# A change to a kernel

A Trainium2 kernel in raw Bass. Each change is traced through the code before it is run; then its result is given, and at the end why.

## The inputs

From the reference program:

~~~python
D_MODEL = 1024
BATCH = 1
SEQ = 512
DEPTH = 1
DEC_BATCH = 1
DEC_SEQ = 512
PAST_LEN = 128
GRID_W = 64
N_MIXERS = 3
EPS = 1e-6
NA_HEADS = 16
NA_HEAD_DIM = D_MODEL // NA_HEADS
NA_MAX_KH = 8
NA_KW = 16
POOL_WINDOWS = (2, 4, 8, 16)
POOL_GROUPS = 4
POOL_GROUP_DIM = D_MODEL // POOL_GROUPS
GLA_HEADS = 4
GLA_DK = D_MODEL // 2
GLA_DV = D_MODEL
GLA_HEAD_K = GLA_DK // GLA_HEADS
GLA_HEAD_V = GLA_DV // GLA_HEADS
GLA_GATE_RANK = 16
GLA_GATE_TAU = 16.0
GLA_CHUNK = 64
GLA_IN_WIDTH = 2 * GLA_DK + 2 * GLA_DV + 2 * GLA_GATE_RANK
N_EXPERTS = 16
EC_CAPACITY = 2
D_EXPERT = 2048
kernel_name = 'hybrid_bidir_encoder_na_pool_gla_ec'
_drawn_inputs = setup_inputs
def setup_inputs(seed: int = 0) -> dict:
    key = jax.random.key(seed)
    ks = jax.random.split(key, 24)
    n_a, n_b, n_c = _mixer_counts()
    nrm = jax.random.normal
    f32 = jnp.float32
    return {
        'x_prompt': nrm(ks[0], (BATCH, SEQ, D_MODEL), f32),
        'x_sample': nrm(ks[1], (DEC_BATCH, DEC_SEQ, D_MODEL), f32),
        'norm_mix_g': 1.0 + 0.02 * nrm(ks[2], (DEPTH, D_MODEL), f32),
        'norm_ffn_g': 1.0 + 0.02 * nrm(ks[3], (DEPTH, D_MODEL), f32),
        'final_norm_g': 1.0 + 0.02 * nrm(ks[4], (D_MODEL,), f32),
        'na_w_qkv': nrm(ks[5], (n_a, D_MODEL, 3 * D_MODEL), f32) * D_MODEL ** -0.5,
        'na_rpb': 0.02 * nrm(ks[6], (n_a, NA_HEADS, 2 * NA_MAX_KH - 1, 2 * NA_KW - 1), f32),
        'na_w_o': nrm(ks[7], (n_a, D_MODEL, D_MODEL), f32) * D_MODEL ** -0.5,
        'pool_w': nrm(ks[8], (n_b, POOL_GROUPS, POOL_GROUP_DIM, POOL_GROUP_DIM), f32) * POOL_GROUP_DIM ** -0.5,
        'pool_scale': 1.0 + 0.02 * nrm(ks[9], (n_b, D_MODEL), f32),
        'gla_w_in': nrm(ks[10], (n_c, D_MODEL, GLA_IN_WIDTH), f32) * D_MODEL ** -0.5,
        'gla_w_gate_f': nrm(ks[11], (n_c, GLA_GATE_RANK, GLA_DK), f32) * GLA_GATE_RANK ** -0.5,
        'gla_b_gate_f': 0.1 * nrm(ks[12], (n_c, GLA_DK), f32),
        'gla_w_gate_b': nrm(ks[13], (n_c, GLA_GATE_RANK, GLA_DK), f32) * GLA_GATE_RANK ** -0.5,
        'gla_b_gate_b': 0.1 * nrm(ks[14], (n_c, GLA_DK), f32),
        'gla_norm_g': 1.0 + 0.02 * nrm(ks[15], (n_c, GLA_DV), f32),
        'gla_w_o': nrm(ks[16], (n_c, GLA_DV, D_MODEL), f32) * GLA_DV ** -0.5,
        'router_w': nrm(ks[17], (DEPTH, D_MODEL, N_EXPERTS), f32) * D_MODEL ** -0.5,
        'moe_w_gate': nrm(ks[18], (DEPTH, N_EXPERTS, D_MODEL, D_EXPERT), f32) * D_MODEL ** -0.5,
        'moe_w_up': nrm(ks[19], (DEPTH, N_EXPERTS, D_MODEL, D_EXPERT), f32) * D_MODEL ** -0.5,
        'moe_w_down': nrm(ks[20], (DEPTH, N_EXPERTS, D_EXPERT, D_MODEL), f32) * D_EXPERT ** -0.5,
    }
def setup_inputs(seed=0):
    import zlib
    import numpy as np
    out = dict(_drawn_inputs(seed))
    spreads = {}
    factors = {'norm_mix_g': 5.91, 'norm_ffn_g': 3.479, 'final_norm_g': 2.87, 'na_rpb': 7.863}
    for name, (base, spread) in spreads.items():
        noise = np.random.default_rng([zlib.crc32(name.encode()), seed]).standard_normal(out[name].shape)
        drawn = base * np.exp(spread * noise) if base else spread * noise
        out[name] = __import__('jax').numpy.asarray(drawn.astype(out[name].dtype))
    for name, factor in factors.items():
        out[name] = (out[name] * factor).astype(out[name].dtype)
    return out
~~~

## The kernel

This version passes the check below. Parts that the changes do not touch are left out, as marked.

~~~python
import numpy as np
import concourse.bass as bass
from concourse import mybir
from contextlib import ExitStack
F32 = mybir.dt.float32
F32R = mybir.dt.float32r
U32 = mybir.dt.uint32
ALU = mybir.AluOpType
ACT = mybir.ActivationFunctionType
AX = mybir.AxisListType
P = 128
D = 1024
T = 512
TRUNKS = 2
# ... lines 15 to 18 left out
HEADS = 16
HD = D // HEADS
E = 16
CAP = 2 * T // E
# ... lines 23 to 28 left out
WIN = 2 * P
WIN_COL = [min(max(QCOLS * i - KW // 2, 0), GRID_W - WIN // ROWS) for i in range(TILES)]
KIND = [0, 1, 1, 2]
PAIRED = 2
HALF_TILES = TILES // 2
# ... lines 34 to 36 left out
GC = GROUP * HD
RAW_SLOTS = 8
SLOTS = 4
PAIR = 2048
# ... lines 41 to 48 left out
O_JOBS = [(f"o{n}", b) for n, b in enumerate((5, 0, 1, 5, 0, 1, 5, 0))]
QK_JOBS = [("q0", 5), ("k0", 0), ("q1", 1), ("k1", 5)]
V_JOBS = [("v0", 0), ("v1", 1), ("v2", 0), ("v3", 1)]
STAGES = {
    "pre": QK_JOBS,
    "first": [*V_JOBS, *QK_JOBS],
    "second": [*W_JOBS, *QK_JOBS],
    "third": [*V_JOBS, *W_JOBS_THIRD, *QK_JOBS],
    "last": [*W_JOBS, *O_JOBS],
}
GROUP_STAGES = ("first", "second", "third", "last")
PAIRS = [("q", 0), ("k", 0), ("v", 0), ("v", 1), ("q", 1), ("k", 1), ("w", 0), ("q", 2), ("k", 2), ("v", 2), ("v", 3),
         ("w", 1), ("q", 3), ("k", 3), ("w", 2), ("w", 3)]
FRONT_PAIRS = TRUNKS * len(PAIRS)
ROUTER_BANKS = (2, 6)
SPLIT_ORDER = [*range(KC // 2, KC), *range(KC // 2)]
PIECES = 2 * TILES
IDLE_BANK = 2
Q_PARTS = 4
K_PARTS = 2
RSTD_BANKS = (6, 6)
FIRST_K_BANK = 4
K_BANK = 5
PAIR_BANKS = (6, 2)
def stage_name(g):
    return GROUP_STAGES[g]
def pair_number(b, what, g):
    if g >= GROUPS:
        b, g = b + 1, g - GROUPS
    return len(PAIRS) * b + PAIRS.index((what, g))
def slot_of(what, g):
    return PAIRS.index((what, g)) % SLOTS
def b_last(b, kind):
    return b + 1 < TRUNKS or kind != "last"
def jobs_before(b, g, bank):
    counts = [sum(k == bank for _, k in STAGES[n]) for n in ("pre", *GROUP_STAGES)]
    return b * sum(counts) + (0 if g is None else sum(counts[:g + 1]))
def turn(b, g, job):
    jobs = STAGES["pre" if g is None else stage_name(g)]
    at = [n for n, _ in jobs].index(job)
    bank = jobs[at][1]
    return bank, jobs_before(b, g, bank) + sum(k == bank for _, k in jobs[:at])
AHEAD = 3
FIN_TILES = TRUNKS * TILES
FIN_SQUARE = 1
WHOLE_PAIRS = (14, 15)
HT_AFTER = 6
QUARTER = 32
QUARTERS = P // QUARTER
PART_AT = P
LISTS = 2 * TRUNKS * E
PICK_STEPS = 3 * (CAP // 8) - 1
SCALED_TILES = (FIN_TILES - 2, FIN_TILES - 1)
SQUARE_ORDER = (0, *range(FIN_SQUARE + 1, TILES), *SCALED_TILES, *range(TILES, SCALED_TILES[0]))
LAST_BEST = (2 + PICK_STEPS + 2 + 4) + 2 + PICK_STEPS - 1
EARLY_BANK = 1
THIRD_SLOTS = (2, 3)
THIRD_KC = 4
FIRST_SPLIT = 4
# ... lines 108 to 113 stand in the diff
def encoder_kernel(nc, x, x_t, g_mix, g_ffn_col, g_ffn, g_fin, w_qkv, bias, w_o, router_w, w_gate, w_up, w_down, identity, y):
    h_dram = nc.dram_tensor("h_rows", [TRUNKS * T, D], F32).ap()
    u_dram = nc.dram_tensor("u_rows", [TRUNKS * T, D], F32).ap()
    wqkv_v = w_qkv.rearrange("(k p) n -> p k n", p=P)
    wo_v = w_o.rearrange("(k p) n -> p k n", p=P)
    with ExitStack() as ctx:
        def sb(name, shape, dt=F32):
            return ctx.enter_context(nc.sbuf_tensor(name, shape, dt))
        def sem(name):
            return ctx.enter_context(nc.semaphore(name))
        ident = sb("ident", [P, P])
        rw = sb("rw", [P, KC, QUARTER])
        adder = sb("adder", [P, E])
        aff = sb("aff", [P, TILES, 2, TRUNKS * E])
        lg = sb("lg", [P, TILES, E])
        g_col = sb("g_col", [P, KC])
        gf_col = sb("gf_col", [P, KC])
        ssq = sb("ssq", [P, 28 + PIECES])
        var = sb("var", [P, 28])
        sdev = sb("sdev", [P, 28])
        rstd = sb("rstd", [P, 28])
        newt = sb("newt", [P, 3, 28])
        mx = sb("mx", [P, 2, TILES])
        nmx = sb("nmx", [P, 2, TILES])
        psum_row = sb("psum_row", [P, 2, TILES])
        rinv = sb("rinv", [P, 2, TILES])
        lstat = sb("lstat", [P, TRUNKS, 3, TILES])
        with ExitStack() as attended:
            piece = attended.enter_context(nc.sbuf_tensor("piece", [P, D // 2], F32))
        topv = sb("topv", [LISTS, CAP])
        topi = sb("topi", [LISTS, CAP], U32)
        topt_all = sb("topt", [P, 3, CAP], U32)
        gv_all = sb("gv", [P, 2, CAP])
        gi = sb("gi", [LISTS, 2, CAP])
        topt, gv = topt_all[0:LISTS, :, :], gv_all[0:LISTS, :, :]
        pick = topt_all[:, :, 0:TRUNKS * E].bitcast(F32)
        lows = topt_all[:, 0:2, TRUNKS * E:CAP].bitcast(F32)
        part_lg = gv_all[:, :, :].rearrange("p a s -> p (a s)")
        gate_w = sb("gate_w", [P, E])
        rows = sb("rows", [P, E], U32)
        first_rows_at = sb("first_rows_at", [CAP, 1], U32)
        def sb_line(name, shape, dt=F32):
            return ctx.enter_context(nc.sbuf_tensor(name, shape, dt, align_bytes=LINE))
        with ExitStack() as front:
            ut_high = front.enter_context(nc.sbuf_tensor("ut_high", [P, KC * T], F32R, align_bytes=LINE))
            ut_rest = front.enter_context(nc.sbuf_tensor("ut_rest", [P, KC * T], F32R, align_bytes=LINE))
        xt_high, xt_rest = sb_line("xt_high", [P, D], F32R), sb_line("xt_rest", [P, D], F32R)
        ht_high, ht_rest = sb_line("ht_high", [P, D], F32R), sb_line("ht_rest", [P, D], F32R)
        raw_more = sb_line("raw_more", [P, 2, PAIR])
        raw = sb_line("raw", [P, SLOTS, PAIR])
        with ExitStack() as shares:
            third = shares.enter_context(nc.sbuf_tensor("third", [P, 2 * SLOTS, PAIR], F32, align_bytes=LINE))
        w_high = sb_line("w_high", [P, SLOTS, PAIR], F32R)
        w_rest = sb_line("w_rest", [P, SLOTS, PAIR], F32R)
        xh = sb_line("xh", [P, TILES, D])
        arena = sb_line("arena", [P, TILES, D])
        early = sb_line("early", [P, TILES * D])
        v_all = sb_line("v", [P, SHARED, TILES, GC])
        v = v_all[:, 0, :, :]
        grow = sb_line("grow", [P, D])
        with ExitStack() as attention:
            bias_sb = attention.enter_context(nc.sbuf_tensor("bias_sb", [P, 2, 3, WIN], F32, align_bytes=LINE))
# ... lines 176 to 185 left out
        bias_of = (bias_sb, early[:, 4 * T:4 * T + PAIRED * 3 * WIN].rearrange("p (a c k) -> p a c k", a=PAIRED, c=3))
# ... lines 187 to 190 left out
        lists_at = 4 * T + PAIRED * 3 * WIN
# ... lines 192 to 208 left out
        ps = ctx.enter_context(nc.psum_tensor("ps", [P, 8 * BANK], F32))
        def bank(b, n=1):
            return ps[:, b * BANK:(b + n) * BANK]
# ... lines 212 to 222 left out
        bias_in = [sem(f"bias_in{s}") for s in range(2)]
        xe_in = [sem(f"xe_in{i}") for i in range(TILES)]
        next_xt_in = [sem(f"next_xt_in{n}") for n in range(2)]
        piece_in, piece_done = sem("piece_in"), sem("piece_done")
        xh_in = sem("xh_in")
        grow_in = sem("grow_in")
        full = {k: sem(f"full{k}") for k in (0, 1, 5)}
        free = {k: sem(f"free{k}") for k in (0, 1, 5)}
        raw_in = [sem(f"raw_in{j}") for j in range(RAW_SLOTS)]
        voff_in = sem("voff_in")
        h_out = sem("h_out")
        u_out = sem("u_out")
        gathered = sem("gathered")
        scattered = sem("scattered")
        ys_free = sem("ys_free")
        h_in = [sem(f"h_in{n}") for n in range(FIN_TILES // 2)]
        whole_done = sem("whole_done")
        y_out = sem("y_out")
        high_done = sem("high_done")
        rest_done = sem("rest_done")
        rest_half = sem("rest_half")
        zeros_done = sem("zeros_done")
        pair_used = sem("pair_used")
        ssq_xa, ssq_xd = sem("ssq_xa"), sem("ssq_xd")
        ssq_f = sem("ssq_f")
        rstd_x = sem("rstd_x")
        rstd_f = sem("rstd_f")
        ssq_h = sem("ssq_h")
        rstd_done = sem("rstd_done")
        var_done = sem("var_done")
        sdev_done = sem("sdev_done")
        norm_step = sem("norm_step")
        scaled = sem("scaled")
        rows_scaled = sem("rows_scaled")
        uth_done = sem("uth_done")
        utr_done = sem("utr_done")
        s_mm = sem("s_mm")
        max_done = sem("max_done")
        nmx_done = sem("nmx_done")
        exp_done = sem("exp_done")
        pt_mm = sem("pt_mm")
        pt_act, pt_dve = sem("pt_act"), sem("pt_dve")
        pv_mm = sem("pv_mm")
        rinv_done = sem("rinv_done")
        norm_done = sem("norm_done")
        ot_done = sem("ot_done")
        oth_done = sem("oth_done")
        rt_mm = sem("rt_mm")
        rt_act, rt_dve = sem("rt_act"), sem("rt_dve")
        rt_used = sem("rt_used")
        part_mm, part_done = sem("part_mm"), sem("part_done")
        rw_done = sem("rw_done")
        lg_step = sem("lg_step")
        lexp_done = sem("lexp_done")
        aff_done = sem("aff_done")
        afft_mm = sem("afft_mm")
        top_step = sem("top_step")
        top_done = sem("top_done")
        route_mm = sem("route_mm")
        route_done = sem("route_done")
        first_done = sem("first_done")
        gate_done = sem("gate_done")
        early_in = sem("early_in")
        early_scaled = sem("early_scaled")
        early_mm = sem("early_mm")
        early_xt_done = sem("early_xt_done")
        early_done = sem("early_done")
        early_silu = sem("early_silu")
        first_half = sem("first_half")
        home_in = [sem(f"home_in{i}") for i in range(SLOTS)]
        third_in = [sem(f"third_in{m}") for m in range(2)]
        third_early, third_used = sem("third_early"), sem("third_used")
        third_silu_done, third_hid_done = sem("third_silu_done"), sem("third_hid_done")
        half_silu, half_hid = sem("half_silu"), sem("half_hid")
        first_xt_done = sem("first_xt_done")
        xt_mm, xth_done, xtr_done = sem("xt_mm"), sem("xth_done"), sem("xtr_done")
        silu_done, hid_done = sem("silu_done"), sem("hid_done")
        ht_mm, hth_done, htr_done = sem("ht_mm"), sem("hth_done"), sem("htr_done")
        last_in = sem("last_in")
        y_last = sem("y_last")
        ssq_d = sem("ssq_d")
        ssq_l = sem("ssq_l")
        rstd_l = sem("rstd_l")
        last_done = sem("last_done")
        h_done = sem("h_done")
        first_half_down = sem("first_half_down")
        last_step = sem("last_step")
        g_copied = sem("g_copied")
        weighted = sem("weighted")
        fin_act = sem("fin_act")
        ys_done = sem("ys_done")
        fin_done = sem("fin_done")
        final_g = bank(0, 2)
        block = ctx.enter_context(nc.Block())
        def ordered(table, h):
            n = TRUNKS * E
            lists = table[h * n:(h + 1) * n, :] if h == 0 else table[h * n:(h + 1) * n, ::-1]
            return lists.rearrange("e (a s) -> e a s", a=1).broadcast_to([n, 2, CAP])
        def body_q(e, i):
            return FRONT_Q + GU_PAIRS // SLOTS + (2 * (GU_PAIRS + D_PAIRS) // SLOTS) * e + i // SLOTS
        def body_turn(e, i):
            return GU_PAIRS // RAW_SLOTS + (2 * (GU_PAIRS + D_PAIRS) // RAW_SLOTS) * e + i // RAW_SLOTS
        def pairs_before(e):
            return SLOTS * (body_q(e, 0) - FRONT_Q)
        def wait_full(eng, b, g, job):
            bank, before = turn(b, g, job)
            eng.wait_ge(full[bank], before + 1)
            return bank
        def wait_copied(eng, b, g, job):
            bank, before = turn(b, g, job)
            eng.wait_ge(free[bank], before + 1)
        ot_last = [ut_high[:, n * 2 * T:(n + 1) * 2 * T].rearrange("p (f t) -> p f t", f=2) for n in range(2)]
        def ot_of(g):
            return ot_last if stage_name(g) == "last" else (ot_high, ot_rest)
        def head_count(b, g):
            return HEADS * b + GROUP * g
        @block.sync
        def _(sp):
            def load(q, j, src):
                if not (isinstance(q, int) and q == 0):
                    sp.wait_ge(rest_done, SLOTS * (q - 1) + j + 1)
                sp.dma_start(raw[:, j, :].rearrange("p (k n) -> p k n", k=src.shape[1]), src).then_inc(raw_in[j], 16)
            def gate_up_rows(e, h, jj):
                rows_ = (w_gate, w_up)[jj % 2][bass.ds(e * D + (jj // 2) * 2 * P, 2 * P), h * HALF:(h + 1) * HALF]
                return rows_.rearrange("(k p) n -> p k n", p=P)
            def down_rows(e, h, jj):
                return w_down[bass.ds(e * F + h * HALF + jj * 2 * P, 2 * P), :].rearrange("(k p) n -> p k n", p=P)
            def load_pair(e, i, src):
                sp.wait_ge(rest_done, SLOTS * (body_q(e, i) - RAW_SLOTS // SLOTS) + i % SLOTS + 1)
# ... lines 352 to 397 left out
            def load_bias(b, g, p):
# ... lines 399 to 402 left out
                if b or g:
                    sp.wait_ge(max_done, TILES * (head_count(b, g) - GROUP + PAIRED * (p + 1)))
                if p and g == 0:
                    sp.wait_ge(utr_done, KC * (b + 1))
                h = GROUP * g + PAIRED * p
                sp.dma_start(bias_of[p].rearrange("p a c k -> p a (c k)"),
                             bias[h * P:(h + PAIRED) * P, :].rearrange("(a p) k -> p a k", p=P)).then_inc(bias_in[p], 16)
            def load_part(slot, part, parts, what, done):
                at, of = slice(part * PAIR // parts, (part + 1) * PAIR // parts), slice(part * KC // parts, (part + 1) * KC // parts)
# ... lines 412 to 488 left out
        def _(pool):
# ... lines 490 to 497 left out
            for b in range(TRUNKS):
# ... lines 499 to 502 left out
                if b + 1 < TRUNKS:
                    pool.wait_ge(s_mm, HEADS * (b + 1))
                    pool.wait_ge(max_done, TILES * HEADS * (b + 1))
                    for n in range(2):
                        half = slice((1 - n) * KC // 2, (2 - n) * KC // 2)
# ... lines 508 to 512 left out
                if b + 1 == TRUNKS:
                    pool.wait_ge(route_done, 1)
                    pool.wait_ge(max_done, TILES * (head_count(b, GROUPS - 1) + PAIRED))
# ... lines 516 to 564 left out
        def _(act):
            def high(q, j):
                act.wait_ge(raw_in[j], 16 * (q + 1))
                nc.scalar.copy(w_high[:, j, :], raw[:, j, :]).then_inc(high_done, 1)
# ... lines 569 to 573 left out
            def root(c):
                act.wait_ge(var_done, c + 2)
                cols = slice(TILES * c, TILES * (c + 1) if c < 3 * TRUNKS else TILES * c + 1)
# ... lines 577 to 590 left out
            def shift_v(b, g):
                wait_copied(act, b, g, "v2")
                wait_copied(act, b, g, "v3")
                act.dma_start(v_off_all[0:HD, :, :, :], v_all[HD:P, :, 0:TILES - 1, :]).then_inc(voff_in, 16)
                act.dma_start(v_off_all[HD:P, :, :, :], v_all[0:HD, :, 1:TILES, :]).then_inc(voff_in, 16)
            def split_ot(A, g, p):
                act.wait_ge(pv_mm, A + PAIRED * (p + 1))
# ... lines 598 to 621 left out
            def first_high(slot, part, parts, ready, done):
                at = slice(part * PAIR // parts, (part + 1) * PAIR // parts)
                act.wait_ge(ready, 16)
                nc.scalar.copy(w_high[:, slot, at], raw[:, slot, at]).then_inc(done, 1)
# ... lines 626 to 744 left out
            for kc in range(KC):
                if kc % 2 == 0:
                    part = kc // 2
                    first_high(0, part, Q_PARTS, wq_in[part] if part < Q_PARTS - 1 else raw_in[0],
                               q_high if part < Q_PARTS - 1 else high_done)
# ... lines 750 to 754 left out
            first_high(1, 1, K_PARTS, raw_in[1], high_done)
# ... lines 756 to 824 left out
            def highs(e, lo, hi):
                for i in range(lo, hi):
                    q, before = (FRONT_Q + i // SLOTS, 0) if e is None else (body_q(e, i), body_turn(e, i))
# ... lines 828 to 832 left out
                    if split_first:
                        act.wait_ge(home_in[i - FIRST_SPLIT], 16)
                    else:
                        act.wait_ge(raw_in[i % RAW_SLOTS], 16 * ((FRONT_Q if i % RAW_SLOTS < SLOTS else 0) + before))
                    src = homes[i - FIRST_SPLIT] if split_first else raws[i % RAW_SLOTS]
                    nc.scalar.copy(w_high[:, i % SLOTS, :], src).then_inc(high_done, 1)
            nc.scalar.preload_act_table(ACT.Silu)
            act.sem_inc(high_done, GU_PAIRS + FIRST_SPLIT)
# ... lines 841 to 873 left out
            act.wait_ge(gate_done, TRUNKS)
# ... lines 875 to 913 left out
        def _(dve):
            def rest(q, j, r=None, first=None):
                dve.wait_ge(high_done, SLOTS * q + j + 1)
                src = homes[first] if first is not None else raws[j if r is None else r]
                nc.vector.tensor_tensor(w_rest[:, j, :], src, w_high[:, j, :].bitcast(F32), ALU.subtract).then_inc(rest_done, 1)
            def half_rest_of(q, j, half):
                at = slice(half * PAIR // 2, (half + 1) * PAIR // 2)
                dve.wait_ge(high_done, SLOTS * q + j + 1)
                return nc.vector.tensor_tensor(w_rest[:, j, at], raw[:, j, at], w_high[:, j, at].bitcast(F32), ALU.subtract)
            def first_over_rms(lo):
                cols, n = slice(lo, lo + 2), 2 * lo
# ... lines 925 to 937 left out
            def mean_square(c):
                cols = slice(TILES * c, TILES * (c + 1) if c < 3 * TRUNKS else TILES * c + 1)
# ... lines 940 to 950 left out
            def one_over_rms(c, mean_done=False):
                if not mean_done:
                    mean_square(c)
                cols = slice(TILES * c, TILES * (c + 1) if c < 3 * TRUNKS else TILES * c + 1)
# ... lines 955 to 970 left out
            def biased(A, b, g, hh):
# ... lines 972 to 975 left out
                for i in range(TILES):
                    a, tile = i // HALF_TILES, HALF_TILES * half + i % HALF_TILES
                    nc.vector.tensor_tensor_reduce(out=scores[hh % 2][:, i, :], in0=bank(PAIR_BANKS[hh % 2], 2)[:, i * WIN:(i + 1) * WIN],
# ... lines 979 to 996 left out
            def copy_q(b, g, m):
                k = wait_full(dve, b, g, f"q{m}")
                dve.wait_ge(rstd_t_done, b + 1)
                nc.vector.scalar_tensor_tensor(out=qt[:, m, :], in0=bank(k), scalar=HD ** -0.5, in1=rstd_t,
# ... lines 1001 to 1005 left out
            def add_out(b, g, what, lo, hi):
                for n in range(lo, hi):
                    k = wait_full(dve, b, g, f"{what}{n}")
                    part = xh[:, n // 2, (n % 2) * BANK:(n % 2 + 1) * BANK]
                    nc.vector.tensor_tensor(part, bank(k), part, ALU.add).then_inc(free[k], 1)
# ... lines 1011 to 1027 left out
            def first_rest(slot, part, parts, ready, count, done):
                at = slice(part * PAIR // parts, (part + 1) * PAIR // parts)
                dve.wait_ge(ready, count)
                nc.vector.tensor_tensor(w_rest[:, slot, at], raw[:, slot, at], w_high[:, slot, at].bitcast(F32), ALU.subtract).then_inc(done, 1)
# ... lines 1032 to 1060 left out
                    best_eight(0, 0)
                copy_pt(A, 0)
                copy_pt(A, 1)
                if picking:
                    for k in range(1, 6):
                        best_eight(0, k)
                rest_pair(b, "w", 0)
                rest_pair(b, "q", 2)
                copy_q(b, g, 0)
                copy_k(b, g, 0)
                split_ot(b, g, 0)
                biased(A, b, g, 2)
                biased(A, b, g, 3)
                normalise_rows(A, 2)
                normalise_rows(A, 3)
                copy_q(b, g, 1)
                copy_pt(A, 2)
                copy_pt(A, 3)
                if picking:
                    best_eight(0, 6)
                    best_eight(0, 7)
                split_ot(b, g, 1)
            def second_group(b):
                g, A = 1, head_count(b, 1)
                biased(A, b, g, 0)
                biased(A, b, g, 1)
                copy_last_k(b, g)
                add_out(b, g, "w", 0, 1)
                normalise_rows(A, 0)
                add_out(b, g, "w", 1, 3)
                normalise_rows(A, 1)
                add_out(b, g, "w", 3, 5)
                copy_pt(A, 0)
                copy_pt(A, 1)
                add_out(b, g, "w", 5, 7)
                rest_pair(b, "k", 2)
                add_out(b, g, "w", 7, 8)
                split_ot(b, g, 0)
                biased(A, b, g, 2)
                biased(A, b, g, 3)
                rest_pair(b, "v", 2)
                normalise_rows(A, 2)
                normalise_rows(A, 3)
                copy_q(b, g, 0)
                rest_pair(b, "v", 3)
                copy_k(b, g, 0)
                copy_pt(A, 2)
                copy_pt(A, 3)
                copy_q(b, g, 1)
                split_ot(b, g, 1)
            def third_group(b):
                g, A = 2, head_count(b, 2)
                biased(A, b, g, 0)
                biased(A, b, g, 1)
                rest_pair(b, "w", 1)
                normalise_rows(A, 0)
                copy_last_k(b, g)
                normalise_rows(A, 1)
                rest_pair(b, "q", 3)
                copy_pt(A, 0)
# ... lines 1121 to 1131 stand in the diff
                rest_pair(b, "w", 2)
                normalise_rows(A, 2)
                normalise_rows(A, 3)
                if b == 0:
                    mean_square(1)
                copy_q(b, g, 0)
                rest_pair(b, "w", 3)
                copy_k(b, g, 0)
                copy_pt(A, 2)
                copy_pt(A, 3)
                split_ot(b, g, 1)
                if b == 0:
                    one_over_rms(1, True)
            def last_group(b):
                g, A, picking = 3, head_count(b, 3), b + 1 == TRUNKS
                biased(A, b, g, 0)
                biased(A, b, g, 1)
                copy_q(b, 2, 1)
                normalise_rows(A, 0)
                normalise_rows(A, 1)
                if b + 1 < TRUNKS:
                    diagonals(b + 1)
                copy_last_k(b, g)
                copy_pt(A, 0)
                copy_pt(A, 1)
                if picking:
                    merge(0)
                if b + 1 < TRUNKS:
                    rest_pair(b, "q", GROUPS)
                biased(A, b, g, 2)
                biased(A, b, g, 3)
                add_out(b, g, "w", 0, 1)
                normalise_rows(A, 2)
                add_out(b, g, "w", 1, 3)
                normalise_rows(A, 3)
                add_out(b, g, "w", 3, 4)
                split_ot(b, g, 0)
                add_out(b, g, "w", 4, 6)
                copy_pt(A, 2)
                copy_pt(A, 3)
                add_out(b, g, "w", 6, 7)
                if b + 1 < TRUNKS:
                    rest_pair(b, "k", GROUPS)
                add_out(b, g, "w", 7, 8)
                split_ot(b, g, 1)
                if b + 1 < TRUNKS:
                    copy_rstd(b + 1)
                add_out(b, g, "o", 0, 3)
                if b + 1 < TRUNKS:
                    split_x(b + 1, 0, 2)
                copy_h(b, 0)
                add_out(b, g, "o", 3, 5)
                if b + 1 < TRUNKS:
                    rest_pair(b, "v", GROUPS)
                copy_h(b, 1)
                add_out(b, g, "o", 5, 7)
                if b + 1 < TRUNKS:
                    split_x(b + 1, 2, KC // 2)
                copy_h(b, 2)
                add_out(b, g, "o", 7, 8)
# ... lines 1192 to 1198 left out
            def fill_lists(b):
                dve.wait_ge(afft_mm, b + 1)
                for h in range(2):
                    half = slice(h * ROWS // 2, (h + 1) * ROWS // 2)
# ... lines 1203 to 1210 left out
            def tables(b):
                link(nc.vector.tensor_scalar(topt[:, 0, :], topi[:, :], GRID_W - 1, ROWS.bit_length() - 1, ALU.bitwise_and, ALU.logical_shift_left))
                link(nc.vector.tensor_scalar(topt[:, 1, :], topi[:, :], GRID_W.bit_length() - 1, None, ALU.logical_shift_right))
                for h in range(2):
                    lists = slice(h * n, (h + 1) * n)
# ... lines 1216 to 1219 left out
            def merge(b):
# ... lines 1221 to 1230 left out
                on, of = slice(b * CAP, (b + 1) * CAP), slice(b * E, (b + 1) * E)
                nc.vector.scalar_tensor_tensor(out=rows[on, :], in0=pick[on, 2, of], scalar=float(b * T), in1=low_i[on, of],
                                               op0=ALU.add, op1=ALU.add).then_inc(route_done, 1)
                nc.vector.tensor_tensor(gate_w[on, :], high_v[on, of], low_v[on, of], ALU.max).then_inc(gate_done, 1)
                dve.wait_ge(gate_done, b + 1)
            dve.wait_ge(g_in, 16)
            for kc in range(KC):
                if kc % 2 == 0:
# ... lines 1239 to 1241 left out
                    else:
                        first_rest(0, part, Q_PARTS, high_done, 1, rest_done)
                split_x(0, kc, kc + 1)
            first_rest(1, 0, K_PARTS, k_high, 1, q_rest)
            first_rest(1, 1, K_PARTS, high_done, 2, rest_done)
# ... lines 1247 to 1320 left out
            def rests(e, lo, hi):
                for i in range(lo, hi):
                    rest(FRONT_Q + i // SLOTS if e is None else body_q(e, i), i % SLOTS, i % RAW_SLOTS)
            dve.sem_inc(rest_done, GU_PAIRS + FIRST_SPLIT)
# ... lines 1325 to 1328 left out
            rest(body_q(0, FIRST_SPLIT), 0, None, 0)
            dve.wait_ge(xtr_done, 1)
            for n in range(2):
                dve.wait_ge(xt_mm, n + 1)
                weights = gf_col[:, n * KC // 2:(n + 1) * KC // 2].rearrange("p (k a) -> p k a", a=1).broadcast_to([P, KC // 2, CAP])
                nc.vector.tensor_tensor(by_chunk[:, n * KC // 2:(n + 1) * KC // 2, :],
                                        bank(ROW_BANKS[n])[:, 0:WIN].rearrange("p (k t) -> p k t", k=KC // 2), weights,
                                        ALU.mult).then_inc(first_xt_done, 1)
            rest(body_q(0, FIRST_SPLIT), 1, None, 1)
# ... lines 1338 to 1341 left out
            rest(body_q(0, FIRST_SPLIT), 2, None, 2)
            rest(body_q(0, FIRST_SPLIT), 3, None, 3)
            dve.wait_ge(first_half, 1)
            dve.wait_ge(rest_done, SLOTS * body_q(0, FIRST_SPLIT) + 2)
# ... lines 1346 to 1396 left out
            def add_last(n):
                cols = slice(n * BANK, (n + 1) * BANK)
                nc.vector.scalar_tensor_tensor(out=last_h[:, cols], in0=bank(4 + n), scalar=gate_w[:, E - 1:E], in1=last_h[:, cols],
                                               op0=ALU.mult, op1=ALU.add).then_inc(h_done, 1)
            def weight_last(n):
                cols = slice(n * BANK, (n + 1) * BANK)
# ... lines 1403 to 1429 left out
        def _(pe):
# ... lines 1431 to 1436 left out
            def w(j, lo, n):
                return w_high[:, j, lo:lo + n], w_rest[:, j, lo:lo + n]
# ... lines 1439 to 1445 left out
            def project_t(b, g, job, n, lo=0, hi=KC):
# ... lines 1447 to 1455 left out
                for step in range(lo, hi):
# ... lines 1457 to 1459 left out
                    at = slice(kc * T, (kc + 1) * T)
# ... lines 1461 to 1464 left out
            def project_v(b, g, lo, n):
                j = n % SLOTS
                out = [bank(open_job(b, g, f"v{i}")).rearrange("p (a n) -> p a n", a=SHARED) for i in (lo, lo + 1)]
                if lo == 0:
                    pe.wait_ge(high_done, n + SHARED)
                for i in (0, 1):
                    for kc in range(KC):
                        at = slice(kc * T + (lo + i) * P, kc * T + (lo + i + 1) * P)
                        for tokens in (ut_high, ut_rest):
                            nc.tensor.matmul(out[i], tokens[:, at], w_high[:, j:j + SHARED, kc * GC:(kc + 1) * GC],
# ... lines 1475 to 1477 left out
                for i in (0, 1):
                    for kc in range(KC):
                        at = slice(kc * T + (lo + i) * P, kc * T + (lo + i + 1) * P)
# ... lines 1481 to 1501 left out
            def score(A, b, g, hh):
# ... lines 1503 to 1509 left out
                if not (isinstance(A, int) and A + hh < PAIRED):
                    pe.wait_ge(pt_dve, A + hh - 1)
                    pe.wait_ge(pt_act, A + hh - 1)
                for i in range(HALF_TILES):
                    tile = HALF_TILES * half + i
                    lo = WIN_COL[tile] * ROWS
                    for a in range(PAIRED):
                        at, on = (HALF_TILES * a + i) * WIN, slice(a * HD, (a + 1) * HD)
                        last = nc.tensor.matmul(bank(PAIR_BANKS[half], 2)[:, at:at + WIN], qt[on, p, tile * P:(tile + 1) * P],
                                                kt[on, p, lo:lo + WIN], start=True, stop=True)
                last.then_inc(s_mm, 1)
            def turn_probabilities(A, hh):
                pe.wait_ge(norm_done, TILES * (A + hh + 1))
                for i in range(TILES):
                    for c in range(2):
                        at = i * WIN + c * P
                        last = nc.tensor.transpose(bank(PAIR_BANKS[hh % 2], 2)[:, at:at + P], scores[hh % 2][:, i, c * P:(c + 1) * P], ident[:, :])
                last.then_inc(pt_mm, 1)
            def values(A, b, g, hh):
# ... lines 1529 to 1539 left out
                if isinstance(A, int) and A + hh == 2 * HEADS - GROUP:
                    pe.wait_ge(gate_done, 1)
                for i in range(HALF_TILES):
                    tile = HALF_TILES * half + i
                    row = WIN_COL[tile] * ROWS
                    for c in range(2):
                        for a in range(PAIRED):
                            at, head = (HALF_TILES * a + i) * WIN + c * P, PAIRED * p + a
                            vals = (v_off_all if row % P else v_all)[:, g % SHARED, row // P + c, head * HD:(head + 1) * HD]
                            last = nc.tensor.matmul(bank(4)[a * HD:(a + 1) * HD, tile * P:(tile + 1) * P], vals, pt[half][:, at:at + P],
# ... lines 1550 to 1687 left out
            def whole_gate_up(kc, n, gate_at, up_at, start, stop):
                lhs = early_xt[:, kc * CAP:(kc + 1) * CAP]
                if n == 2:
                    slot, cols = THIRD_SLOTS[kc // THIRD_KC], slice(kc % THIRD_KC * BANK, (kc % THIRD_KC + 1) * BANK)
# ... lines 1692 to 1695 left out
                cols = slice(k * HALF + n * BANK, k * HALF + (n + 1) * BANK)
# ... lines 1697 to 1699 left out
            def early_gate_up(kc):
                for r in (2 * (kc // 2), 2 * (kc // 2) + 1):
                    pe.wait_ge(raw_in[r], 16 * ((FRONT_Q if r < SLOTS else 0) + 1))
                for n in range(2):
                    last = whole_gate_up(kc, n, slice(CAP, P), slice(0, CAP), kc == 0, kc == KC - 1)
# ... lines 1705 to 1726 left out
                pe.wait_ge(part_done, TILES * b + i + 1)
                nc.tensor.matmul(bank(4)[:, i * E:(i + 1) * E], part_lg[:, :], adder[:, :], start=True, stop=True).then_inc(rt_used, 1)
            def before_groups(b):
                n = pair_number(b, "q", 0)
                for job, pair in (("k0", n + 1), ("q1", n)):
                    project_t(b, None, job, pair)
                score(head_count(b, 0), b, 0, 0)
                score(head_count(b, 0), b, 0, 1)
                project_t(b, None, "k1", n + 1)
            def first_queries():
                q_slot = slot_of("q", 0)
                def product(m, kc, high_x, high_w):
                    at, cols = slice(kc * T, (kc + 1) * T), slice(kc * GC + m * P, kc * GC + (m + 1) * P)
                    return nc.tensor.matmul(bank((5, 1)[m]), (w_high if high_w else w_rest)[:, q_slot, cols], (ut_high if high_x else ut_rest)[:, at],
                                            start=kc == 0 and high_x and high_w, stop=kc == KC - 1 and not high_x)
                for kc in range(KC):
                    if kc % 2 == 0:
                        part = kc // 2
                        if part < Q_PARTS - 1:
                            pe.wait_ge(q_high, part + 1)
                        else:
                            pe.wait_ge(high_done, 1)
                    pe.wait_ge(uth_done, kc + 1)
                    for m in range(2):
                        product(m, kc, True, True)
                    if kc % 2 == 0:
                        if part < Q_PARTS - 1:
                            pe.wait_ge(q_rest, part + 1)
                        else:
                            pe.wait_ge(rest_done, 1)
                    for m in range(2):
                        product(m, kc, True, False)
                    pe.wait_ge(utr_done, kc + 1)
                    for m in range(2):
                        last = product(m, kc, False, True)
                        if kc == KC - 1:
                            last.then_inc(full[(5, 1)[m]], 1)
            def idle_products(n):
                for _ in range(n):
                    nc.tensor.matmul(bank(IDLE_BANK)[:, (TILES - 1) * P:TILES * P], v[:, 0, 0:P], v[:, 0, 0:P], start=True, stop=True)
            pe.wait_ge(zeros_done, 2)
            idle_products(10)
            first_queries()
            project_t(0, None, "k0", 1)
            project_t(0, None, "k1", 1, 0, 3)
            spread_rstd(0)
            project_t(0, None, "k1", 1, 3, 6)
            score(0, 0, 0, 0)
            score(0, 0, 0, 1)
            project_t(0, None, "k1", 1, 6)
            for b in range(TRUNKS):
                if b:
                    turn_lists(0)
                first_group(b)
                second_group(b)
                third_group(b)
                last_group(b)
                if b + 1 < TRUNKS:
                    before_groups(b + 1)
# ... lines 1786 to 1791 stand in the diff
            early_gate_up(0)
            turn_lists(1)
            for kc in range(1, KC):
                _, last = early_gate_up(kc)
            last.then_inc(early_done, 1)
            def early_third(lo, hi):
                for kc in range(lo, hi):
                    if kc % THIRD_KC == 0:
                        pe.wait_ge(third_in[kc // THIRD_KC], 32)
                    _, last = whole_gate_up(kc, 2, slice(CAP, P), slice(0, CAP), kc == 0, kc == KC - 1)
                return last
            early_third(0, 1)
            turn_idle(4)
            turn_tables(1)
            early_third(1, KC).then_inc(third_early, 1)
            def first_rows():
                pe.wait_ge(gathered, 16)
                for kc in range(KC):
                    n, at = kc // (KC // 2), kc % (KC // 2) * CAP
                    if kc == KC // 2:
                        pe.wait_ge(gate_done, TRUNKS)
                    last = nc.tensor.transpose(bank(ROW_BANKS[n])[:, at:at + CAP], xg[0:CAP, kc * P:(kc + 1) * P], ident[0:CAP, 0:CAP])
                    if kc % (KC // 2) == KC // 2 - 1:
                        last.then_inc(xt_mm, 1)
            def rows_t(e, before):
                pe.wait_ge(rows_scaled, e)
                if before is not None:
                    pe.wait_ge(htr_done, before)
                for kc in range(KC):
                    last = nc.tensor.transpose(bank(6, 2)[:, kc * P:(kc + 1) * P], xg[:, kc * P:(kc + 1) * P], ident[:, :])
                    if kc % (KC // 2) == KC // 2 - 1:
                        last.then_inc(xt_mm, 1)
            def gate_up(s, q_of, first=0, end=GU_PAIRS):
                for i in range(first, end):
                    j = i % SLOTS
                    pe.wait_ge(rest_done, SLOTS * q_of(i) + j + 1)
                    for k in range(2):
                        kc = 2 * (i // 2) + k
                        at = slice(kc * P, (kc + 1) * P)
                        last = products([(bank(2 * (i % 2) + n), xt_high[:, at], xt_rest[:, at], *w(j, k * HALF + n * BANK, BANK),
                                          kc == 0, kc == KC - 1) for n in range(2)])
                    last.then_inc(pair_used, 1)
            def down(s, h, q_of, lo, first=0, end=D_PAIRS, lhs=(ht_high, ht_rest)):
                pe.wait_ge(htr_done, s + 1)
                for i in range(lo + first, lo + end):
                    j = i % SLOTS
                    pe.wait_ge(rest_done, SLOTS * q_of(i) + j + 1)
                    for k in range(2):
                        c = 2 * (i - lo) + k
                        at = slice(c * P, (c + 1) * P)
                        last = products([(bank(4 + n), lhs[0][:, at], lhs[1][:, at], *w(j, k * D + n * BANK, BANK),
                                          h == 0 and c == 0, h == 1 and c == 7) for n in range(2)])
                    last.then_inc(pair_used, 1)
            def fourth(i):
                j, what = i % SLOTS, i % 2
                pe.wait_ge(rest_done, SLOTS * body_q(0, i) + j + 1)
                for k in range(THIRD_KC):
                    kc = THIRD_KC * ((i - FIRST_SPLIT) // 2) + k
                    at = slice(kc * P, (kc + 1) * P)
                    last = products([(bank(FOURTH_BANKS[what]), xt_high[:, at], xt_rest[:, at], *w(j, k * BANK, BANK), kc == 0, kc == KC - 1)])
                last.then_inc(pair_used, 1)
            def hidden_t(s, lo=0, hi=HALF // P):
                if not isinstance(s, int):
                    pe.wait_ge(hid_done, s + 1)
                elif s == 0:
                    pe.wait_ge(half_hid if lo == 0 else hid_done, 1)
                    pe.wait_ge(third_hid_done, 1)
                else:
                    pe.wait_ge(hid_done, s + 1)
                for c in range(lo, hi):
                    src = third_hid if isinstance(s, int) and s == 1 and c < BANK // P else hid
# ... lines 1863 to 1869 stand in the diff
                if kc == KC // 2:
                    pe.wait_ge(first_xt_done, 2)
                _, last = whole_gate_up(kc, 2, slice(0, CAP), slice(CAP, P), kc == 0, kc == KC - 1)
            last.then_inc(third_used, 1)
            for kc in range(KC):
                _, last = whole_gate_up(kc, 0, slice(0, CAP), slice(CAP, P), kc == 0, kc == KC - 1)
            last.then_inc(first_half, 1)
            for kc in range(KC):
                gate, up = whole_gate_up(kc, 1, slice(0, CAP), slice(CAP, P), kc == 0, kc == KC - 1)
                if kc % 2:
                    gate.then_inc(pair_used, 1)
                    up.then_inc(pair_used, 1 if kc < KC - 1 else 1 + FIRST_SPLIT)
            pe.wait_ge(xtr_done, 2)
            hidden_t(0, 0, BANK // P)
            fourth(4)
            hidden_t(0, BANK // P)
            for i in range(5, GU_PAIRS):
                fourth(i)
            def rest_of_expert(e):
                at = lambda s: lambda i: body_q(e, s + i)
                rows_t(e + 1, 2 * e + 1)
                pe.wait_ge(ys_done, e + 1)
                down(2 * e, 0, at(0), 8)
                pe.wait_ge(xtr_done, e + 3)
                hidden_t(2 * e + 1)
                gate_up(2 * e + 2, at(12))
                down(2 * e + 1, 1, at(0), 20)
                hidden_t(2 * e + 2)
            rest_of_expert(0)
            with pe.Fori(1, E - 1) as e:
                gate_up(2 * e + 1, lambda i: body_q(e, i))
                rest_of_expert(e)
            at = lambda s: lambda i: body_q(E - 1, s + i)
            gate_up(2 * E - 1, at(0))
            pe.wait_ge(ys_done, E)
            down(2 * E - 2, 0, at(0), 8, 0, 2)
            hidden_t(2 * E - 1)
            down(2 * E - 2, 0, at(0), 8, 2, 4)
            down(2 * E - 1, 1, at(0), 12, 0, 2, lhs=(xt_high, xt_rest))
            pe.wait_ge(whole_done, 1)
            for i in WHOLE_PAIRS:
                pe.wait_ge(raw_in[i % RAW_SLOTS], 16 * body_turn(E - 1, i))
            for n in range(2):
                for i in WHOLE_PAIRS:
                    r = i % RAW_SLOTS
                    for k in range(2):
                        c = 2 * (i - 12) + k
                        last = nc.tensor.matmul(bank(4 + n), whole[:, (c - 4) * P:(c - 3) * P],
                                                raws[r][:, k * D + n * BANK:k * D + (n + 1) * BANK], start=False, stop=c == 7)
                last.then_inc((first_half_down, pair_used)[n], 1 if n == 0 else len(WHOLE_PAIRS))
def bias_layout(rpb):
    q, k = np.arange(P), np.arange(WIN)
    out = []
    for i in (0, 1, 3):
        qc, kcol = QCOLS * i + q // ROWS, WIN_COL[i] + k // ROWS
        start = np.clip(qc - KW // 2, 0, GRID_W - KW)
        inside = (kcol[None] >= start[:, None]) & (kcol[None] < start[:, None] + KW)
        dr = (k % ROWS)[None] - (q % ROWS)[:, None] + KH - 1
        dc = np.where(inside, kcol[None] - qc[:, None] + KW - 1, 0)
        out.append(np.where(inside[None], rpb[:, dr, dc], np.float32(MASKED)))
    return np.ascontiguousarray(np.stack(out, 2).reshape(HEADS * P, 3 * WIN))
# ... lines 1931 to 1959 left out
~~~

## The check

Each version is built for the chip and then run in the instruction-level simulator with its race detector on. The run must end, and the outputs must be finite and agree with the reference within bounds. A version can fail by a data race, a semaphore race, a deadlock, NaN or inf, wrong values, a read of memory that it has not written, or a refusal by the build. The simulator fills memory that was never written with NaN and refuses most reads of bytes that still belong to an earlier tile. The race detector takes semaphore waits and drains, with what follows from them, as order. Queue order serves between TensorE's matmuls and transposes, except in the row-tile case below; on another engine it does not order a compute instruction's write after an earlier compute instruction's read, whatever the distance. It also counts as data races, when nothing orders them, two engines on one PSUM bank and 32-partition quadrant, reads included; two matmuls from different row tiles of one tiling mode into one bank and quadrant; and two Pool instructions in which different Q7 cores both read or both write the same 16 partitions, the cores being counted from each operand's start partition. A wait on an engine's compute instruction covers its earlier compute instructions. Most reads of SBUF or PSUM bytes last written under another tensor's name are refused, padding included.

## Change 1, to the kernel above

~~~diff
--- before.py
+++ after.py
@@ -108,6 +108,7 @@
 THIRD_BANKS = (5, 7)
 FOURTH_BANKS = (0, 2)
 TURN_BANK = 4
+IDLE_BANKS = (4, 6)
 LIST_BANKS = (4, 6)
 TABLE_BANKS = (4, 6)
 ROW_BANKS = (4, 6)
@@ -1121,11 +1122,11 @@
                 copy_pt(A, 1)
                 if b + 1 == TRUNKS:
                     tables(0)
-                add_out(b, g, "w", 0, 1)
+                add_out(b, g, "w", 0, 2)
                 half_rest_pair(b, "k", 3, 0, rest_half)
-                add_out(b, g, "w", 1, 3)
+                add_out(b, g, "w", 2, 4)
                 half_rest_pair(b, "k", 3, 1, rest_done)
-                add_out(b, g, "w", 3, 8)
+                add_out(b, g, "w", 4, 8)
                 split_ot(b, g, 0)
                 biased(A, b, g, 2)
                 biased(A, b, g, 3)
@@ -1786,6 +1787,12 @@
             def turn_idle(n):
                 for _ in range(n):
                     nc.tensor.transpose(bank(TURN_BANK)[:, 3 * P:4 * P], ident[:, :], ident[:, :])
+            def split_idle(n):
+                pe.wait_ge(high_done, SLOTS * body_q(0, FIRST_SPLIT) + 1)
+                for _ in range(n):
+                    for a in range(PAIRED):
+                        on = slice(a * HD, (a + 1) * HD)
+                        nc.tensor.matmul(bank(IDLE_BANKS[a])[:, WIN:2 * WIN], w_high[on, 0, 0:P], w_high[on, 0, P:P + WIN], start=True, stop=True)
             pe.wait_ge(early_xt_done, 1)
             wait_copied(pe, TRUNKS - 1, GROUPS - 1, "o6")
             wait_copied(pe, TRUNKS - 1, GROUPS - 1, "o7")
@@ -1863,7 +1870,7 @@
                     last = nc.tensor.transpose(bank(6, 2)[:, c * P:(c + 1) * P], src[:, c * P:(c + 1) * P], ident[:, :])
                 if hi == HALF // P:
                     last.then_inc(ht_mm, 1)
-            turn_idle(16)
+            split_idle(10)
             first_rows()
             pe.wait_ge(first_xt_done, 1)
             for kc in range(KC):
~~~

### Trace

1. The diff, hunk by hunk.
 - Constants: adds `IDLE_BANKS = (4, 6)`, the numbers that `TABLE_BANKS` and `ROW_BANKS` also hold.
 - `third_group` on VectorE: the `w` additions around the two `half_rest_pair` calls are regrouped from 0-1, 1-3, 3-8 to 0-2, 2-4, 4-8. It touches `xh`, `full`, `free`, `rest_half` and `rest_done`.
 - TensorE: defines `split_idle(n)`, which waits on `high_done`, then issues 2n matmuls from `w_high` slot 0 into banks 4 and 6, columns 256 to 511.
 - TensorE: `turn_idle(16)` before `first_rows()` becomes `split_idle(10)`.

2. The regrouping. `add_out(b, g, what, lo, hi)` runs n in order, each with its `wait_full` and one increment of `free[k]`. The union is still n = 0..7 in ascending order, so increments per bank keep their order and totals.
 Can VectorE now wait for a product that needs a `k 3` half that it has not yet written? The "third" stage lists `[*V_JOBS, *W_JOBS_THIRD, *QK_JOBS]`; every `w` job stands before the q and k jobs, and only the latter consume pair `k 3`. Jobs `w1` and `w3`, which now precede a half, do not need it. `PAIRS.index(("k", 3))` is 13, slot 1; the `w` pair of that stage is index 11, slot 3, a different slot. The bodies of `half_rest_pair` and of TensorE's third group are left out, so their exact waits cannot be read. The printed job order gives no cycle.

3. The wait in `split_idle`. CAP = 2·512/16 = 64. The body layout has 8 gate-and-up pairs (`WHOLE_PAIRS` 14 and 15 are addressed from `i - 12`, and `down` starts at 8), so `body_q(0, 4)` = FRONT_Q + 2 + 1. The target is 4·FRONT_Q + 13.
 ACT executes `act.sem_inc(high_done, GU_PAIRS + FIRST_SPLIT)`, 12 on top of 4·FRONT_Q, reaching 4·FRONT_Q + 12. The next high copy, i = 4 into slot 0 from `homes[0]`, makes 13. So the wait covers the bytes of `w_high[:, 0, :]` that the products read: columns 0 to 383 of 2048, written under the name `w_high`. No unwritten read follows.
 Can it hang? The copy needs `home_in[0]` and possibly waits in left-out lines; VectorE's matching `rest(body_q(0, FIRST_SPLIT), 0, None, 0)` is printed before its `xt_mm` wait, so that copy is not shown to depend on `first_rows`. No hang appears.

4. Legality. `w_high[on, 0, 0:P]` is a [64, 128] stationary operand, `w_high[on, 0, P:P + WIN]` a [64, 256] moving one. Both are F32R and both start at partition 0 or 64. The output is 128 partitions by 256 fp32 = 1024 bytes, columns 256:512, inside one 2 KiB bank. The operands agree.

5. Overwriting of slot 0 later. The next use of the slot is by `fourth(4)`, which reads the same pair. A subsequent refill comes after that pair's `pair_used`, and an increment on a later TensorE instruction covers earlier ones. The idle reads do not add a hazard there.

6. Row tiles inside `split_idle`. For a = 0 the contraction rows are partitions 0 to 63, bank 4. For a = 1 they are partitions 64 to 127, bank 6. Ten trips: trip 0, trip 5 and trip 9 all keep tile 0 on bank 4 and tile 64 on bank 6. Two different row tiles never meet in one bank within the helper. Closed for the helper itself.

7. Neighbour after it: `first_rows`. It waits `gathered >= 16`, then for kc 0..7 transposes `xg[0:CAP, ...]` with `ident[0:CAP, 0:CAP]` into `bank(ROW_BANKS[n])[:, at:at + CAP]`.
 - The input has 64 partitions starting at 0, so K = 64 on row tile 0, and 128 output partitions: a 64-row mode with full columns, as in `split_idle`.
 - kc 0..3 write bank 4, columns 0 to 255. The last idle product there (a = 0) is from row tile 0 too. Same tile, so queue order serves.
 - kc 4..7 write bank 6. The idle products there (a = 1) came from row tile 64, with output on all four quadrants. The transposes come from row tile 0, also on all four quadrants.
 Columns differ (256:512 against 0:256), but the Trainium skill's PSUM page says that different row tiles may not access one bank at the same time and that software must synchronise them; a collision is per bank and quadrant, whatever the address.

8. Does anything order the two in bank 6? Candidates between the last `split_idle` matmul and kc = 4:
 - `pe.wait_ge(gathered, 16)`: a DMA completion. The gather needs row indices from VectorE's `first_done`, not any idle product.
 - `pe.wait_ge(gate_done, TRUNKS)`: incremented by VectorE in `merge`, from the tables turned before `split_idle`. It does not follow an idle product.
 - The four transposes of kc 0..3 lie in between on the queue, but distance is no order across row tiles.
 No matmul in `split_idle` has a `then_inc`, so no engine can wait on one before kc = 4. The first later increment on TensorE is `xt_mm` at kc = 3, and TensorE does not wait back on it before kc = 4; `first_xt_done` is waited after `first_rows()`. The pair stays unordered on every schedule.

9. A second place: VectorE reads. Why does `first_rows` wait `gate_done` exactly at `kc == KC // 2`, when it first enters bank 6? `TABLE_BANKS = (4, 6)`, and `turn_tables(1)` has just filled tables that `merge(1)` uses, with `gate_w` the last instruction, from `high_v` and `low_v`. The removed `turn_idle` stayed in bank 4, though it too ran ahead of this wait. `split_idle` writes bank 6 before it. Whether the `high_done` copy already stands behind `gate_done` on ACT is in left-out lines, as is the definition of the tables' views. This one is possible, not established.

10. Neighbour before: `early_third(1, KC)` uses K = 128 operands into `THIRD_BANKS = (5, 7)`, not banks 4 or 6, so no same-bank meeting. `turn_tables(1)` writes bank 6 and its body is left out.

11. Weighing. The regrouping, operands, initialisation and semaphore count close. The certain fault is bank 6: the a = 1 products from row tile 64, then the kc = 4 transpose from row tile 0, with neither wait following the products. The VectorE table read of the same bank is a possible second fault of the same kind, perhaps met earlier. The forecast is a reported PSUM data race.

Verdict before the run: it fails with a data race (chance of passing: 6 in 100).

### Result

The version failed with a data race.

~~~text
PsumBankConflict: PSUM bank conflict (core 0): PE WRITE(ps) and the earlier DVE READ(ps) both use PSUM bank 6, partitions 0-31, and nothing orders them: the earlier instruction is DVE instruction #816 and engine PE is only synchronized with DVE instructions through #813.
Prior Instruction I-2907 : DVE TensorScalarPtr wait:S[top_step]>=60 out=[dt.float32@topt_set+64:[[192, 128], [1, 32]]] in=[dt.float32@ps_set+3168:[[4096, 128], [1, 32]], 4, dt.float32@topt_set+96:[[192, 128], [1, 32]]] op0=AluOpType.add reverse0=False op1=AluOpType.subtract reverse1=False apply_transpose=False is_tensor_scalar_addr=False is_scalar_tensor_tensor=True is_tensor_tensor_scan=False negate_second_output=False  update:S[top_step]++1
Current Instruction I-6180 :  PE Matmult out=[dt.float32@ps_set+3328:[[4096, 128], [1, 256]]] in=[dt.float32r@w_high_set+524416:[[8192, 64], [1, 256]], dt.float32r@w_high_set+524288:[[8192, 64], [1, 128]]] start_tensor_calc=True stop_tensor_calc=True tile_size=(64, 128) tile_position=(64, 0) 
~~~

## Trying a fix

Step 9's possible fault is real: I-6180, `split_idle`'s a = 1 product, writes bank 6 while DVE #816, I-2907, is unordered; PE covers only #813. The repair needs `gate_done` before the products and, for step 8's row tiles, a completion wait before kc = 4; other banks hold results.

~~~diff
--- before.py
+++ after.py
@@ -284,4 +284,5 @@
         first_done = sem("first_done")
         gate_done = sem("gate_done")
+        idle_done = sem("idle_done")
         early_in = sem("early_in")
         early_scaled = sem("early_scaled")
@@ -1789,9 +1790,11 @@
                     nc.tensor.transpose(bank(TURN_BANK)[:, 3 * P:4 * P], ident[:, :], ident[:, :])
             def split_idle(n):
+                pe.wait_ge(gate_done, TRUNKS)
                 pe.wait_ge(high_done, SLOTS * body_q(0, FIRST_SPLIT) + 1)
                 for _ in range(n):
                     for a in range(PAIRED):
                         on = slice(a * HD, (a + 1) * HD)
-                        nc.tensor.matmul(bank(IDLE_BANKS[a])[:, WIN:2 * WIN], w_high[on, 0, 0:P], w_high[on, 0, P:P + WIN], start=True, stop=True)
+                        last = nc.tensor.matmul(bank(IDLE_BANKS[a])[:, WIN:2 * WIN], w_high[on, 0, 0:P], w_high[on, 0, P:P + WIN], start=True, stop=True)
+                last.then_inc(idle_done, 1)
             pe.wait_ge(early_xt_done, 1)
             wait_copied(pe, TRUNKS - 1, GROUPS - 1, "o6")
@@ -1817,5 +1820,5 @@
                     n, at = kc // (KC // 2), kc % (KC // 2) * CAP
                     if kc == KC // 2:
-                        pe.wait_ge(gate_done, TRUNKS)
+                        pe.wait_ge(idle_done, 1)
                     last = nc.tensor.transpose(bank(ROW_BANKS[n])[:, at:at + CAP], xg[0:CAP, kc * P:(kc + 1) * P], ident[0:CAP, 0:CAP])
                     if kc % (KC // 2) == KC // 2 - 1:
~~~

`gate_done` at 2 follows the table reads, so bank 6 is free before the first product. `idle_done` follows the last product from row tile 64, so the kc = 4 transpose is ordered after it. The earlier wait could deadlock only if `merge(1)` needed `first_rows`, which is unlikely since the gather needs its routes. One semaphore is added. Left-out table and copy code remains the main risk. Chance of passing: 86 in 100.

The patched version passed the check.

The pass confirms that the `gate_done` wait removes the reported conflict and that the regrouped additions can stay; the patched version was not run on a chip. No run tested `idle_done` alone. The patch cures the fault. It gives up overlap of the filler with the end of `merge(1)`, and holds the bank 4 products too, where no conflict was reported. That "other banks hold results" rests partly on left-out lines, as does the forecast's gather argument.

## Why change 1 failed

The deciding rule is the check's: two engines on one PSUM bank and 32-partition quadrant need an order, even at disjoint columns. Before the change, `turn_idle` wrote only bank 4, and TensorE's wait on `gate_done` at `kc == KC // 2` stood before its next write to bank 6. The wait on ScalarE's `high_done` did not carry that order.

The Trainium skill's PSUM page says such an overlap raises a collision even at disjoint columns and can corrupt the read, so a chip would be harmed when the two meet. Not run on a chip.

The trace in hindsight. The outcome was forecast rightly, but the leading cause named was not the one reported. Steps 7 and 8 decided it with two row tiles in bank 6; the message reports VectorE's table read against the idle product.

Step 9 held the real pair but left it "possible, not established". The message settles that doubt: `high_done` did not carry `gate_done`. Step 11 ranked it second.

The target 4·FRONT_Q + 13, index 13 and the bank columns recount correctly.

Step 2's group bodies, step 3's starting count, step 5's refill order and step 10's operands rested on left-out lines. That I-2907 is a table read of `merge(1)` rests on left-out lines too; the message shows only that it is VectorE's read of bank 6.

The row-tile hazard, likely real by the check's text, was not reported. The patched version orders it with `last.then_inc(idle_done, 1)` and `pe.wait_ge(idle_done, 1)`.

To carry over. When filler matmuls are moved into another PSUM bank, find the accesses to the same bank and quadrant, reads and writes, by other engines and by TensorE from other row tiles, before and after the filler. Check that each is ordered against the filler; a wait that stands only before the next real writer does not order the filler.
